# A change to a kernel

A Trainium2 kernel in raw Bass. Each change is traced through the code before it is run; then its result is given, and at the end why.

## The inputs

From the reference program:

~~~python
D_MODEL = 1024
BATCH = 1
SEQ = 512
DEPTH = 2
GRID_W = 64
CTX_LEN = 256
HEAD_DIM = 64
N_HEADS_A = 8
N_KV_A = 2
N_HEADS_B = 8
N_HEADS_C = 8
N_KV_C = 2
MIX_WIDTH = HEAD_DIM * (N_HEADS_A + N_HEADS_B + N_HEADS_C)
Q_BLOCK = 128
NB_ROWS = 8
NB_COLS = 16
WINDOW = 128
ROPE_THETA = 10000.0
EPS = 1e-6
IN_SIZES = (
    N_HEADS_A * HEAD_DIM, N_KV_A * HEAD_DIM, N_KV_A * HEAD_DIM,
    N_HEADS_B * HEAD_DIM, N_HEADS_B * HEAD_DIM, N_HEADS_B * HEAD_DIM,
    N_HEADS_C * HEAD_DIM, N_KV_C * HEAD_DIM, N_KV_C * HEAD_DIM,
    MIX_WIDTH,
)
IN_WIDTH = sum(IN_SIZES)
N_EVEN = (DEPTH + 1) // 2
N_ODD = DEPTH // 2
RNN_WIDTH = D_MODEL // 2
LRU_HEADS = 8
LRU_HEAD_DIM = RNN_WIDTH // LRU_HEADS
LRU_CONV = 4
LRU_C = 8.0
LRU_A_MIN = 0.9
LRU_A_MAX = 0.999
HYENA_WIDTH = D_MODEL // 2
HYENA_ORDER = 2
HYENA_SHORT_CONV = 3
FILTER_EMB = 33
FILTER_HIDDEN = 64
HYENA_DECAY_TARGET = 1e-2
HYENA_FAST_PCT = 0.3
HYENA_SLOW_PCT = 1.5
HYENA_SHIFT = 0.05
CONF_KERNEL = 31
N_MOD = 6
def setup_inputs(seed=0):
    out = dict(first_inputs(seed))
    for name, value in second_inputs(seed + 1).items():
        if name != "x":
            out[name + "_2"] = value
    return out
def setup_inputs(seed=0):
    import zlib
    import numpy as np
    out = dict(_drawn_inputs(seed))
    spreads = {}
    factors = {'q_norm_a': 8.0,
     'k_norm_a': 8.0,
     'rpb_b': 8.0,
     'sink_c': 8.0,
     'conv_a_b_2': 3.457,
     'lru_br_2': 64.0,
     'lru_bi_2': 38.52,
     'conv_b_b_2': 7.634,
     'cf_b1_2': 8.0,
     'cf_dw_b_2': 8.0,
     'cf_ln_g_2': 2.8,
     'cf_ln_b_2': 33.04,
     'cf_b2_2': 24.26,
     'norm2_g_2': 2.72}
    for name, (base, spread) in spreads.items():
        noise = np.random.default_rng([zlib.crc32(name.encode()), seed]).standard_normal(out[name].shape)
        drawn = base * np.exp(spread * noise) if base else spread * noise
        out[name] = __import__('jax').numpy.asarray(drawn.astype(out[name].dtype))
    for name, factor in factors.items():
        out[name] = (out[name] * factor).astype(out[name].dtype)
    return out
~~~

## The kernel

This version passes the check below. Parts that the changes do not touch are left out, as marked.

~~~python
import numpy as np
import concourse.bass as bass
from concourse import mybir
from contextlib import ExitStack
P = 128
D = 1024
KT = D // P
N = 512
NC = 256
NA = N + NC
TT = N // P
DEPTH = 2
HD = 64
GRID_W = 64
ROWS = N // GRID_W
N_EXPERTS = 16
CAP = 2 * N // N_EXPERTS
EPS = 1e-6
RING = 4
RING_MORE = 2
UNIT = 2048
MASKED = -1e30
PAIRS = [("B", j) for j in range(4)] + [("A", j) for j in range(4)] + [("C", j) for j in range(4)]
LRU_BEFORE = [0, 3, 5, 8]
HYENA_UNITS = ["window", "dft_in", "dft_out"]
TAPS = ROWS - 1
# ... lines 27 to 51 left out
NEAR_FROM = {0: 0, 1: 64, 2: 192, 3: 320, 6: 384}
BIAS_N = 6 * P
MOD_UNITS = 4
FIRST_STEPS = 2
# ... lines 56 to 59 left out
MODS_DONE = [sum(MOD_ROWS[x][0] <= g for x, _ in MOD_OPS) for g in range(4)]
ROW_DONE = [sum(x <= row for x, _ in MOD_OPS) for row in range(len(MOD_ROWS))]
STEPS = [6 * len(PAIRS), TT * len(PAIRS)]
SECOND_VECTORS = 3
def mod_step(x):
# ... lines 65 to 71 stand in the diff
        return [("mm", i, what, part, k) for part in range(parts) for k in range(KT)]
    def by_tokens(tiles):
        return [("vt", i, t, k) for t in tiles for k in range(KT)]
    if kind == "B":
        out = through("k", 2) + through("q", parts) + through("v", 2)
# ... lines 77 to 88 left out
    if kind == "C":
        return out + gates[:KT] + [("rope_q", i)] + gates[KT:] if parts == 2 else out + gates + [("rope_q", i)]
    if parts == 2:
        return out + gates[:KT] + [("norm_q", i)] + gates[KT:] + [("rope_q", i)]
    return out + [("norm_q", i)] + gates + [("rope_q", i)]
def weight(item):
# ... lines 95 to 111 stand in the diff
            at = min(int(done * tiles / total), tiles - 1)
            done += weight(item)
            if item[0].startswith(("norm_", "rope_")):
                least = min(at + (before is not None and before >= at), tiles - 1)
            at = max(at, least)
            before = at
# ... lines 118 to 124 stand in the diff
        if n >= 0:
            order.append(("T", n))
            at = n + (STEPS[0] if layer else 0)
# ... lines 128 to 134 stand in the diff
            order.append(("E", n + 1))
        if layer == 0 and n == MODS_SECOND:
            order.append(("vectors", 1))
        order += todo
        if n >= 0:
            if not slots[n]:
                order.append(("clock", 2))
            order.append(("O", n))
    return steps, order
MODS_SECOND = 7 * 6 - 1
def unit_order():
    first = [("ada", 0, u) for u in range(MOD_UNITS * FIRST_STEPS)]
# ... lines 147 to 153 stand in the diff
    first += [("w_in_2", 0, u) for u in range(10)]
    first += [(table, 0, 0) for table in HYENA_UNITS]
    first += [("w_out_2", 0, u) for u in range(4)]
    second = [("cf_w1", 0, u) for u in range(8)] + [("cf_w2", 0, u) for u in range(4)]
    return first, second
PRODUCTS = [(1, "X"), (2, "Z"), (6, "X"), (5, "Y"), (7, "X"), (3, "Y"), (4, "X")]
OUT_TILES = 6
SQUARES_BEFORE = {"attention": [KT, 2 * KT], "even": 4 * KT}
class Count:
# ... lines 163 to 165 left out
        self.seen = {}
# ... lines 167 to 169 left out
    def next(self, name, k=1):
        self.seen[name] = self.seen.get(name, 0) + k
        return self.value(self.seen[name], self.per.get(name, 0))
# ... lines 173 to 181 left out
    def next_unit(self, k=1):
        self.units += k
        return self.units - 1
    def next_pj(self):
        self.pj_bank = 1 - self.pj_bank
        self.pj += 1
        return self.use_pj(self.pj_bank)
# ... lines 189 to 210 left out
def build(nc, A):
# ... lines 212 to 215 left out
    first_units, second_units = unit_order()
    MOE_UNITS = 24
    MOE_PAIRS = N_EXPERTS // 2
    MOE_ALL = MOE_UNITS * MOE_PAIRS
    MOE_RING = 16
# ... lines 221 to 224 left out
    with ExitStack() as ctx:
        def sb(name, shape):
            return ctx.enter_context(nc.sbuf_tensor(name, shape, F))
        def pb(name, shape):
            return ctx.enter_context(nc.psum_tensor(name, shape, F))
        W = sb("W", [P, RING + RING_MORE, UNIT])
        MODV = W[:, RING, :].rearrange("p (c k) -> p c k", c=2)
        MODW = W[:, RING + 1, :].rearrange("p (s k) -> p s k", s=2)
        XC = sb("XC", [P, KT, NA])
        HT = sb("HT", [P, KT, NA])
# ... lines 235 to 243 left out
        ARENA_N = 24000
        ARENA_AND_RS = sb("ARENA", [P, ARENA_N + NA])
        ARENA = ARENA_AND_RS[:, 0:ARENA_N]
        RS = ARENA_AND_RS[:, ARENA_N:]
        BIG = [pb(f"BIG{s}", [P, 1024]) for s in range(2)]
        PT = pb("PT", [P, 1024])
        PJ = [pb(f"PJ{s}", [P, 512]) for s in range(2)]
        MODP = PJ[1]
        def const(name, a=0, n=None):
            n = n if n is not None else dict(CONSTS)[name]
            return CONST[:, COFF[name] + a:COFF[name] + a + n]
# ... lines 255 to 275 left out
        at = Arena()
        U = at(12, NA)
        Q_AT = at.at
        Q = at(2, NA)
        K = at(2, NA)
        V = at(2, 7, P)
        SQT = at(NA)
        GATE_T = at(NA)
        SG = at(2, NA)
# ... lines 285 to 287 left out
        ROPE_AT = at.at
# ... lines 289 to 291 left out
        at = Arena()
# ... lines 293 to 301 left out
        LT = at(NA)
# ... lines 303 to 309 left out
        at.at = lru_start
# ... lines 311 to 320 left out
        at.at = hyena_tail
# ... lines 322 to 330 left out
        FILT_W = FILT_W3[0:65, :].rearrange("p (o w n) -> p o w n", o=2, w=2)
# ... lines 332 to 337 left out
        at = Arena()
        CU = at(KT, N)
        CY = at(KT, N)
# ... lines 341 to 343 left out
        at = Arena()
        HTOK = at(TT, D)
        XS = at(KT, P)
        HX = at(D)
# ... lines 348 to 353 left out
        PROBS = at(TT, N_EXPERTS)
        SLOT = at(TT, N_EXPERTS + 2)
        MAX8 = at(8)
        SMALL = at(16)
# ... lines 358 to 361 left out
        at.at = conformer_end
# ... lines 363 to 380 left out
        def sem(name):
            return ctx.enter_context(nc.semaphore(name))
        consts_loaded = sem("consts_loaded")
        x_loaded = sem("x_loaded")
        ctx2_loaded = sem("ctx2_loaded")
        unit_loaded = [sem(f"unit_loaded{s}") for s in range(RING)]
# ... lines 387 to 397 left out
        rs_ready = sem("rs_ready")
        h_scaled = sem("h_scaled")
        h_ready = sem("h_ready")
        qk_squared = sem("qk_squared")
        qk_rs = sem("qk_rs")
# ... lines 403 to 408 stand in the diff
        max_ready = sem("max_ready")
        probs_exp = sem("probs_exp")
        probs_scaled = sem("probs_scaled")
        t_filled = sem("t_filled")
# ... lines 413 to 418 left out
        o_read = sem("o_read")
# ... lines 420 to 463 left out
        probs_ready = sem("probs_ready")
        slots_ready = sem("slots_ready")
        logits_exp = sem("logits_exp")
        onehot_ready = sem("onehot_ready")
# ... lines 468 to 473 stand in the diff
            return TOKEN_SUMS[:, x, 0:OUT_TILES * n].rearrange("p (k n) -> p k n", n=n)
        def weight_sum(pair, x):
            if pair == 0:
                return FIRST_WEIGHT_SUMS[:, x, :]
# ... lines 478 to 506 left out
        def by_columns(tokens):
            return tokens.rearrange("p (r c) -> p c r", c=GRID_W)
# ... lines 509 to 514 left out
        def token_tile(t):
            first = t // 2 + 2 * P * (t % 2)
            return slice(first, first + 2 * P - 1, 2)
        block = ctx.enter_context(nc.Block())
# ... lines 519 to 521 left out
        def _(sp):
# ... lines 523 to 579 left out
            for u in range(len(second_units)):
                n = ring_base[0] + u
                before = moe_base[0] + MOE_ALL - (MOE_RING - u if u < RING else RING - u)
# ... lines 583 to 590 left out
        def _(pool):
# ... lines 592 to 597 left out
            def load_mod_rows(x):
                if x >= 2:
                    pool.wait_ge(mod_made, ROW_DONE[x - 2])
                pool.dma_start(MODW[:, x % 2, :], A["mod_rows"][x]).then_inc(mod_loaded[x % 2], 16)
            def load_mod_vectors(which):
                if which == 1:
                    pool.wait_ge(mod_made, MODS_DONE[1])
                pool.dma_start(MODV, A["mod_vectors"][which]).then_inc(mod_vectors_loaded, 16)
            def free_at(x):
                return max(mod_step(y) for y, (row, _) in enumerate(MOD_OPS) if row == x)
# ... lines 608 to 613 stand in the diff
            for layer in range(DEPTH):
                pool.dma_start(ROUTER[:, layer * KT * N_EXPERTS:(layer + 1) * KT * N_EXPERTS], A["router"][layer]).then_inc(router_loaded, 16)
# ... lines 616 to 623 stand in the diff
                else:
                    load_mod_vectors(1)
            pool.wait_ge(h_scaled, 4 * KT)
            pool.dma_start(XC[:, :, N:NA], A["ctx2"]).then_inc(ctx2_loaded, 16)
            pool.wait_ge(mod_made, len(MOD_OPS))
            pool.dma_start(W[:, RING, :], A["lru"]).then_inc(lru_w_loaded, 16)
            pool.dma_start(W[:, RING + 1, :], A["filt_w3"]).then_inc(filt_w_loaded, 16)
            pool.wait_ge(h_ready, KT * 6)
            pool.dma_start(FSMALL, A["filt_small"]).then_inc(hyena_loaded, 16)
        @block.tensor
        def _(pe):
            me = Count()
            unit = {"n": 0, "open": 0}
            def mm(out, lhsT, rhs, start, stop, skip=False):
                ins = pe.matmul(out, lhsT, rhs, start=start, stop=stop, skip_group_check=skip)
                if unit["open"]:
                    assert not (start and stop)
                    ins.then_inc(unit_used, unit["open"])
                    unit["open"] = 0
                return ins
            def next_unit():
                n = unit["n"]
                unit["n"] += 1
                pe.wait_ge(unit_loaded[n % RING], 16 * (n // RING + 1))
                return W[:, n % RING, :]
            def unit_done():
                unit["open"] += 1
# ... lines 651 to 742 left out
            def next_pj():
                use = me.next_pj()
                if use[1]:
                    pe.wait_ge(pj_free[use[0]], use[1])
                return use
            def attention(layer):
                steps, order = schedule(layer)
                nq = NA if layer == 0 else N
                k_ready, q_ready, v_ready, raw_use, buf_of, weights = {}, {}, {}, {}, {}, {}
                units_through = {}
                steps_before = me.steps
# ... lines 754 to 760 stand in the diff
                    if what == "mm":
                        _, i, which, part, k = item
                        if (part, k) == (0, 0) and which in ("k", "q"):
                            weights[which] = next_unit().rearrange("p (k n) -> p k n", k=KT)
                            if which == "k":
# ... lines 766 to 773 left out
                        if which == "k" and i == 0:
                            pe.wait_ge(h_ready, me.next("h_ready"))
                        last = mm(PJ[use[0]][:, 0:b - a], w[:, k, cols], HT[:, k, a:b], k == 0, k == KT - 1)
                        if k == KT - 1:
                            last.then_inc(pj_filled, 1)
                            raw_use[which, i] = use
                            if PAIRS[i][0] == "B":
# ... lines 781 to 786 stand in the diff
                            use = next_pj()
                        last = mm(PJ[use[0]][:, t % 4 * P:t % 4 * P + P], HT[:, k, t * P:t * P + P],
                                  weights["k"][:, k, P:2 * P], k == 0, k == KT - 1)
                        if k == KT - 1 and t in (3, 5):
                            last.then_inc(pj_filled, 1)
                        if k == KT - 1 and t == 5:
                            unit_done()
# ... lines 794 to 805 stand in the diff
                        pe.wait_ge(qk_squared, me.next("qk_squared"))
                        for a, b in ((0, N), (N, NA if what == "norm_k" else nq)):
                            if b > a:
                                use = next_pj()
                                pe.matmul(PJ[use[0]][:, 0:b - a], const("blk"), SQT[:, a:b],
                                          start=True, stop=True).then_inc(pj_filled, 1)
                    elif what.startswith("rope_"):
                        if PAIRS[x][0] == "A":
                            pe.wait_ge(qk_normed, me.next("qk_normed"))
                        else:
                            raw = raw_use[what[5:], x]
                            pe.wait_ge(pj_free[raw[0]], raw[1] + 1)
                        src = K[:, kv % 2, 0:N] if what == "rope_k" else Q[:, x % 2, 0:N]
                        use = next_pj()
                        pe.matmul(PJ[use[0]][:, 0:N], const("rot"), src, start=True, stop=True)\
                            .then_inc(pj_filled, 1)
# ... lines 822 to 827 left out
                    elif what == "S":
# ... lines 829 to 841 left out
                        if t < TT and kind == "B":
                            starts = [NEAR_FROM[tile] for tile in NEAR_TILES[t]]
                            pieces = [(starts[0], 2 * P)] if starts[1] == starts[0] + P else [(y, P) for y in starts]
                            for y, (start, width) in enumerate(pieces):
                                for h in range(2):
                                    rows = slice(HD * h, HD * h + HD)
# ... lines 848 to 850 left out
                        elif t < TT:
                            a, b = (0, TT) if kind == "A" else (max(t - 1, 0), min(t + 1, TT - 1) + 1)
                            for h in range(2):
                                rows = slice(HD * h, HD * h + HD)
                                pe.matmul(BIG[h][:, N - (b - a) * P:N], Q[rows, i % 2, t * P:t * P + P],
                                          keys[rows, a * P:b * P], start=True, stop=True)
                        for h in range(2):
                            rows = slice(HD * h, HD * h + HD)
                            pe.matmul(BIG[h][:, N:NA], Q[rows, i % 2, t * P:t * P + P], keys[rows, N:NA],
                                      start=True, stop=True).then_inc(scores_filled, 1)
                    elif what in ("T", "T2"):
                        i, t = steps[x]
                        tiles = prob_tiles(PAIRS[i][0], t)
# ... lines 864 to 880 left out
                    elif what == "O":
# ... lines 882 to 889 left out
                        tiles = key_tiles(kind, t)
# ... lines 891 to 1025 left out
                                                    HY[:, c, token_tile(2 * half + t)], const("ident"))
# ... lines 1027 to 1126 left out
            def experts(layer):
# ... lines 1128 to 1198 left out
                def expert_pair(done, last_pair):
# ... lines 1200 to 1244 left out
                    for t in range(TT):
                        ins = pe.transpose(PT[:, t * P:t * P + P],
# ... lines 1247 to 1262 left out
                    for f in range(KT):
                        ins = pe.transpose(PT[:, f * P:f * P + P], HX[:, of_tile(f)], const("ident"))
# ... lines 1265 to 1327 left out
        def _(act):
# ... lines 1329 to 1346 left out
            def root_of_mean(n, summed=False):
                if not summed:
                    k_use = me.next_big()
                    act.wait_ge(big_filled, me.fills(k_use))
                    act.activation(RS[:, 0:n], BIG[k_use % 2][:, 0:n], ACT.Copy).then_inc(big_free[k_use % 2], 1)
                k_use = me.next_big()
                act.wait_ge(big_filled, me.fills(k_use))
                act.activation(RS[:, 0:n], BIG[k_use % 2][:, 0:n], ACT.Ln, bias=EPSC[:, 0:1],
                               scale=1.0 / (D if summed else 32 * D))\
                    .then_inc(big_free[k_use % 2], 1)
                act.wait_ge(big_free[k_use % 2], me.over(k_use))
                act.activation(RS[:, 0:n], RS[:, 0:n], ACT.Exp, scale=-0.5).then_inc(rs_ready, 1)
            def shift_all(n, shift):
                for c, (a, b) in enumerate(((0, N), (N, n))):
                    for k in range(KT if b > a else 0):
                        act.wait_ge(h_scaled, me.next("h_scaled"))
                        act.activation(HT[:, k, a:b], HT[:, k, a:b], ACT.Identity, bias=shift(k, c)).then_inc(h_ready, 1)
            def attention(layer):
# ... lines 1365 to 1371 stand in the diff
                        _, i, which, part, k = item
                        if which == "k" and (part, k) == (0, 0):
                            kv += 1
                        if k == 0:
                            use = me.next_pj()
# ... lines 1377 to 1381 left out
                        act.wait_ge(pj_filled, use[2])
                        src = PJ[use[0]][:, 0:b - a]
                        if which == "g":
                            act.activation(GATE_T[:, a:b], src, ACT.Tanh, scale=0.5).then_inc(gate_tanh, 1)
                            continue
                        dst = {"k": K[:, kv % 2, :], "q": Q[:, i % 2, :], "v": SQT}[which]
                        scale = HD ** -0.5 if which == "q" and kind != "A" else 1.0
                        out = dst[:, a:b]
                        if kind == "B" and part == 0:
                            out, src = out.rearrange("p (c r) -> p c r", r=ROWS), by_columns(src)
                        act.activation(out, src, ACT.Copy, scale=scale).then_inc(pj_free[use[0]], 1)
                        if kind == "A" and b == n:
                            if which == "q" and j == 0:
# ... lines 1395 to 1400 stand in the diff
                    elif what == "v_tokens":
                        me.next_pj()
                        me.next_pj()
                    elif what.startswith("norm_"):
                        n = NA if what == "norm_k" else nq
                        scale, bias = (1.0 / HD, 0) if what == "norm_k" else (1.0, 1)
                        for a, b in ((0, N), (N, n)):
                            if b > a:
                                use = me.next_pj()
                                act.wait_ge(pj_filled, use[2])
                                act.activation(SQT[:, a:b], PJ[use[0]][:, 0:b - a], ACT.Ln,
                                               bias=EPSC[:, bias:bias + 1], scale=scale)\
                                    .then_inc(pj_free[use[0]], 1)
                        act.wait_ge(pj_free[use[0]], use[1] + 1)
# ... lines 1415 to 1421 stand in the diff
                            me.next("qk_normed")
                    elif what.startswith("rope_"):
                        me.next_pj()
                    elif what == "E":
                        i, t = steps[x]
# ... lines 1427 to 1453 left out
            def square(raw):
                k_use, dst, n = raw
                act.wait_ge(pj_free[k_use[0]], k_use[1] + 1)
                act.activation(SQT[:, 0:n], dst[:, 0:n], ACT.Square).then_inc(qk_squared, 1)
                act.preload_act_table_set("natural_log_exp_and_others")
# ... lines 1459 to 1559 left out
            def conformer():
# ... lines 1561 to 1591 left out
                uses = list(range(me.big, me.big + KT))
# ... lines 1593 to 1669 left out
        def _(dve):
# ... lines 1671 to 1690 left out
            def add_squares(n, m, before):
                if m >= 2:
                    dve.wait_ge(squares, before + m)
                    ins = dve.tensor_tensor(HT[:, m - 1, 0:n], HT[:, m - 1, 0:n], HT[:, m - 2, 0:n], ALU.add)
# ... lines 1695 to 1698 left out
            def norm(n, weight, group, scale_chunk, dst, done, summed=False):
# ... lines 1700 to 1705 left out
                for c in range(2 if n > N else 1):
                    a, b = (0, N) if c == 0 else (N, NA)
                    for k in range(KT):
                        factor = COEF[:, c * KT + k:c * KT + k + 1] if group is not None else weight[:, k:k + 1]
                        dve.scalar_tensor_tensor(dst[:, k, a:b], XC[:, k, a:b], factor, RS[:, a:b],
                                                 ALU.mult, ALU.mult).then_inc(done, 1)
            def add_gated(n, gates, before, tiles=range(KT)):
                for m in tiles:
                    k_use = me.next_big()
                    dve.wait_ge(big_filled, me.fills(k_use))
                    for c in range(2 if n > N else 1):
                        a, b = (0, N) if c == 0 else (N, NA)
                        ins = dve.scalar_tensor_tensor(XC[:, m, a:b], BIG[k_use % 2][:, a:b], gates(m, c),
# ... lines 1719 to 1728 stand in the diff
                        _, i, which, part, k = item
                        if which == "k" and (part, k) == (0, 0):
                            kv += 1
                        if k == 0:
                            use = me.next_pj()
                        if k == KT - 1 and which == "g":
                            a, b = (0, N) if part == 0 else (N, NA)
                            dve.wait_ge(gate_tanh, me.next("gate_tanh"))
                            dve.scalar_tensor_tensor(SG[:, i % 2, a:b], GATE_T[:, a:b], 1.0,
                                                     PJ[use[0]][:, 0:b - a], ALU.add, ALU.mult)\
                                .then_inc(pj_free[use[0]], 1)
                    elif what == "vt":
                        if item[2] in (0, 4) and item[3] == 0:
# ... lines 1742 to 1750 stand in the diff
                        dve.wait_ge(qk_rs, me.next("qk_rs"))
                        dst, n, w = (K[:, kv % 2, :], NA, "kn") if what == "norm_k" else (Q[:, x % 2, :], nq, "qn")
                        dve.scalar_tensor_tensor(dst[:, 0:n], dst[:, 0:n], vec(w, layer), SQT[:, 0:n],
                                                 ALU.mult, ALU.mult).then_inc(qk_normed, 1)
                        dve.wait_ge(qk_normed, me.next("qk_normed"))
                    elif what.startswith("rope_"):
                        dst = K[:, kv % 2, 0:N] if what == "rope_k" else Q[:, x % 2, 0:N]
                        use = me.next_pj()
                        dve.wait_ge(pj_filled, use[2])
# ... lines 1760 to 1762 left out
                        dve.tensor_tensor(ROPE_T, PJ[use[0]][:, 0:N], const("sin"), ALU.mult)\
                            .then_inc(pj_free[use[0]], 1)
                        link(dve.tensor_tensor(dst, dst, const("cos"), ALU.mult))
                        dve.wait_ge(pj_free[use[0]], use[1] + 1)
                        dve.tensor_tensor(dst, dst, ROPE_T, ALU.add).then_inc(qk_roped, 1)
# ... lines 1768 to 1798 left out
                dve.wait_ge(o_read, me.steps)
                outputs_from_products(layer, nq)
            def weight_sums_of(layer, pair):
                at = out_units[layer] + 2 * pair
                for n in (at, at + 1):
                    dve.wait_ge(unit_loaded[n % RING], 16 * (n // RING + 1))
# ... lines 1805 to 1808 left out
                dve.tensor_tensor(s2, s1, a[:, 0:half], ALU.subtract).then_inc(weight_sums, 1)
                dve.wait_ge(weight_sums, me.next("weight_sums"))
                dve.tensor_tensor(s3, a[:, 0:half], b[:, 0:half], ALU.subtract)
                dve.tensor_tensor(s4, a[:, half:2 * half], s2, ALU.subtract).then_inc(weight_sums, 1)
                me.next("weight_sums")
            out_units = [first_units.index(("w_out", layer, 0)) for layer in range(DEPTH)]
# ... lines 1815 to 1820 stand in the diff
                        parts = [(n, min(nq, N), 0), (N, nq, 1)] if nq > N else [(n, nq, 0)]
                    for a, b, c in parts:
                        off = n if second else 0
                        ins = dve.scalar_tensor_tensor(XC[:, m, a:b], source[:, a - off:b - off], mod(layer, 2, m, c),
                                                       XC[:, m, a:b], ALU.mult, ALU.add)
                    ins.then_inc(products_read, 1)
                def read(pair, position):
                    m = 2 * pair
                    source = product_banks(me, pair)[PRODUCTS[position][1]]
                    dve.wait_ge(products_filled, products_through(layer, pair, position + 1))
                    if position:
                        dve.wait_ge(products_read, products_through(layer, pair, position))
                    add(m + (position in (3, 4, 6)), position in (2, 3, 4, 5), source)
                    if position in (5, 6):
                        dve.wait_ge(products_read, products_through(layer, pair, position + 1))
                        add_squares(nq, m + position - 5, before)
                early, late = U[:, 0:OUT_TILES, :], U[:, OUT_TILES:, :]
                t1, t2, t3, t4 = (token_sum(x, n) for x in range(4))
# ... lines 1839 to 1852 left out
            def values(kv, part, use, tiles=6):
                dve.wait_ge(pj_filled, use[2])
                a, b = (0, 4) if part == 0 else (4, tiles)
                dve.tensor_copy(V[:, kv % 2, a:b, :].rearrange("p a b -> p (a b)"), PJ[use[0]][:, 0:(b - a) * P])\
                    .then_inc(pj_free[use[0]], 1)
            def maximum(layer, i, h, t, c):
# ... lines 1859 to 1861 left out
                if kind == "B" and t < TT:
# ... lines 1863 to 1865 left out
                    a, _ = score_span(kind, t)
                    ins = dve.tensor_tensor(out[:, a:N], out[:, a:N],
# ... lines 1868 to 1883 left out
            def convolve(dst, raw, n, taps, weight, bias):
                link(dve.tensor_scalar(dst, raw[:, 0:n], weight(0), bias, ALU.mult, ALU.add))
                for j in range(1, taps):
                    ins = dve.scalar_tensor_tensor(dst, raw[:, j:j + n], weight(j), dst, ALU.mult, ALU.add)
# ... lines 1888 to 1890 left out
            def even_layer():
# ... lines 1892 to 1943 left out
                def lru_scans(t):
                    for d in range(2):
# ... lines 1946 to 1948 left out
                        if d == 0:
                            link(dve.tensor_tensor_scan(h[:, N:NA], a[:, N:NA], LT[:, N:NA], 0.0, ALU.mult, ALU.add))
                            ins = dve.tensor_tensor_scan(h[:, 0:N], a[:, 0:N], LT[:, 0:N], h[:, NA - 1:NA],
# ... lines 1952 to 2226 left out
    half = HD // 2
# ... lines 2228 to 2267 left out
def lay_out(x):
# ... lines 2269 to 2305 left out
                   np.cumsum([0, 512, 128, 128, 512, 512, 512, 512, 128, 128])))
    def pair_cols(i):
        kind, j = PAIRS[i]
        base = {"A": 0, "B": 512, "C": 1024}[kind]
        heads = (2 * j, 2 * j + 1) if kind == "B" else (j, j + 4)
# ... lines 2311 to 2321 stand in the diff
            mixed = pair_cols(i)
            own = mixed - {"A": 0, "B": 512, "C": 1024}[kind]
            w_in_units.append(np.concatenate([off["q" + kind] + own, off["gate"] + mixed]))
    out_rows = np.concatenate([pair_cols(i) for i in range(12)])
    order2 = np.concatenate([np.arange(512, 1024), np.arange(512), np.arange(1024, 2560)])
# ... lines 2327 to 2357 left out
    first, second = unit_order()
# ... lines 2359 to 2407 left out
~~~

## The check

Each version is built for the chip and then run in the instruction-level simulator with its race detector on. The run must end, and the outputs must be finite and agree with the reference within bounds. A version can fail by a data race, a semaphore race, a deadlock, NaN or inf, wrong values, a read of memory that it has not written, or a refusal by the build. The simulator fills memory that was never written with NaN and refuses most reads of bytes that still belong to an earlier tile.

## Change 1, to the kernel above

~~~diff
--- before.py
+++ after.py
@@ -65,7 +65,51 @@
     first = sum(g < 2 for g, _ in (MOD_ROWS[y] for y, _ in MOD_OPS))
     late = SECOND_VECTORS if x >= first else 0
     return late + x * (sum(STEPS) - SECOND_VECTORS - 1) // len(MOD_OPS)
+BLOCK_PRODUCTS = [1, 2, 6, 5, 7, 3, 4]
+BLOCK_K = KT // 2
+BLOCK_N = NA // 2
+def by_blocks(i, which, first=0, end=len(BLOCK_PRODUCTS)):
+    return [("block", i, which, position, k) for position in range(first, end) for k in range(BLOCK_K)]
+def inserted_by_blocks(i):
+    kind, j = PAIRS[i]
+    out = []
+    if i == 0:
+        out += [("mm", i, what, part, k) for what in ("k", "v") for part in range(2) for k in range(KT)]
+    elif kind == "B":
+        out += by_blocks(i, "kv")
+    elif kind == "A" and j == 0:
+        out += by_blocks(i, "kv", 0, 6) + [("square", i, "k")] + by_blocks(i, "kv", 6)
+        out += [("next", i), ("v_tokens", i), ("norm_k", i)]
+    elif j == 0:
+        out += by_blocks(i, "kv") + [("next", i), ("v_tokens", i)]
+    if kind == "A":
+        out += by_blocks(i, "qg", 0, 6) + [("square", i, "q")] + by_blocks(i, "qg", 6) + [("norm_q", i)]
+    else:
+        out += by_blocks(i, "qg")
+    out.append(("tanh", i))
+    if i == 0:
+        return out + [("v_tokens", i), ("gate", i)]
+    if j == 0 and kind != "B":
+        out.append(("rope_k", i))
+    return out + [("next", i)] + ([("gate", i), ("v_tokens", i)] if kind == "B" else [("rope_q", i), ("gate", i)])
+def block_slots(i, tiles):
+    todo = inserted_by_blocks(i)
+    early = BLOCK_K if PAIRS[i - 1][0] != "B" else 0
+    room = tiles if PAIRS[i][0] == "B" else tiles - 1
+    total, done, least, before = sum(weight(x) for x in todo[early:]), 0, 0, 0
+    out = [(-1, item) for item in todo[:early]]
+    for item in todo[early:]:
+        at = max(min(int(done * room / total), room - 1), least)
+        done += weight(item)
+        if item[0] == "next":
+            least = before + 1
+            continue
+        out.append((at, item))
+        before = at
+    return out
 def inserted(layer, i):
+    if layer == 0:
+        return inserted_by_blocks(i)
     kind, j = PAIRS[i]
     parts = 2 if layer == 0 else 1
     def through(what, parts):
@@ -95,17 +139,29 @@
     what = item[0]
     if what == "mm":
         return 2 if item[3] == 0 else 1
-    return {"vt": 0.5, "v_tokens": 2.5, "norm_k": 3, "norm_q": 3, "rope_k": 2, "rope_q": 2}[what]
+    return {"block": 1.5, "square": 0, "tanh": 0, "gate": 0, "next": 0, "vt": 0.5, "v_tokens": 2.5, "norm_k": 3, "norm_q": 3, "rope_k": 2, "rope_q": 2}[what]
 def late_transposes(layer, i, t):
     kind = PAIRS[i][0]
     keys = 2 if t >= TT else {"A": 6, "B": 4, "C": min(t + 1, TT - 1) - max(t - 1, 0) + 3}[kind]
     return 2 * keys > 8
+def filler(item):
+    if item[0] == "mm":
+        return item[4] < KT - 1
+    return item[0] == "vt" or item[0] == "block" and item[4] < BLOCK_K - 1
+def begins_unit(item):
+    if item[0] == "mm":
+        return item[2] in ("k", "q") and item[3:] == (0, 0)
+    return item[0] == "block" and item[3:] == (0, 0)
 def schedule(layer):
     tiles = 6 if layer == 0 else TT
     steps = [(i, t) for i in range(len(PAIRS)) for t in range(tiles)]
     last = len(steps) - 1
     slots = {n: [] for n in range(-1, last + 1)}
     for i in range(1, len(PAIRS)):
+        if layer == 0:
+            for at, item in block_slots(i, tiles):
+                slots[(i - 1) * tiles - 1 + at].append(item)
+            continue
         todo = inserted(layer, i)
         total, done, least, before = sum(weight(x) for x in todo), 0, 0, None
         for item in todo:
@@ -118,7 +174,7 @@
             slots[(i - 1) * tiles - 1 + at].append(item)
     order = inserted(layer, 0)
     if layer == 0:
-        order.insert(order.index(("mm", 0, "q", 0, 0)), ("vectors", 0))
+        order.insert(order.index(("block", 0, "qg", 0, 0)), ("vectors", 0))
     for n in range(-1, last + 1):
         if n + 1 <= last:
             order.append(("S", n + 1))
@@ -128,7 +184,7 @@
             order += [("mod", x) for x in range(len(MOD_OPS)) if mod_step(x) == at]
         todo = list(slots[n])
         if n >= 0 and late_transposes(layer, *steps[n]):
-            if todo and todo[0][0] == "mm" and todo[0][4] < KT - 1 or todo and todo[0][0] == "vt":
+            if todo and filler(todo[0]):
                 order.append(todo.pop(0))
             order.append(("T2", n))
         if n + 1 <= last:
@@ -147,7 +203,7 @@
     for layer in range(DEPTH):
         u = 0
         for item in schedule(layer)[1]:
-            if item[0] == "mm" and item[2] in ("k", "q") and item[3:] == (0, 0):
+            if begins_unit(item):
                 first.append(("w_in", layer, u))
                 u += 1
         first += [("w_out", layer, m) for m in range(KT)]
@@ -403,6 +459,9 @@
         qk_normed = sem("qk_normed")
         qk_roped = sem("qk_roped")
         gate_tanh = sem("gate_tanh")
+        gated = sem("gated")
+        token_blocks = sem("token_blocks")
+        weights_added = sem("weights_added")
         pj_filled = sem("pj_filled")
         pj_free = [sem("pj_free0"), sem("pj_free1")]
         scores_filled = sem("scores_filled")
@@ -468,6 +527,48 @@
         gates_ready = sem("gates_ready")
         out_ready = sem("out_ready")
         out_stored = sem("out_stored")
+        BLOCK_TOKENS = XC[:, :, :].rearrange("p a b -> p (a b)")\
+            .rearrange("p (x k n) -> p x k n", x=4, n=BLOCK_N)
+        ADDED = ARENA_AND_RS[:, ROPE_AT + N:ROPE_AT + N + 3 * BLOCK_K * P]\
+            .rearrange("p (x k n) -> p x k n", x=3, n=P)
+        def block_uses():
+            units, me, n = [], Count(), -1
+            for item in schedule(0)[1]:
+                what = item[0]
+                if what == "O":
+                    n = item[1] + 1
+                elif what == "mm" and item[4] == 0:
+                    me.next_pj()
+                elif what == "block" and item[4] == 0:
+                    if item[3] == 0:
+                        units.append([])
+                    units[-1].append((me.next_pj()[2], n))
+                elif what == "v_tokens" or what.startswith("norm_"):
+                    me.next_pj()
+                    me.next_pj()
+                elif what.startswith("rope_"):
+                    me.next_pj()
+            return units
+        def block_parts(i, which, dst, src, half):
+            a = half * BLOCK_N
+            if PAIRS[i][0] != "B" or which == "g":
+                return [(dst[:, a:a + BLOCK_N], src[:, 0:BLOCK_N])]
+            rows = BLOCK_N // GRID_W
+            grid = dst[:, 0:N].rearrange("p (c r) -> p c r", r=ROWS)
+            if half == 0:
+                return [(grid[:, :, 0:rows], by_columns(src[:, 0:BLOCK_N]))]
+            n = N - BLOCK_N
+            return [(grid[:, :, rows:ROWS], by_columns(src[:, 0:n])), (dst[:, N:NA], src[:, n:BLOCK_N])]
+        def block_target(i, which, kv, tile):
+            if tile == 0:
+                return which[0], K[:, kv % 2, :] if which == "kv" else Q[:, i % 2, :]
+            if which == "qg":
+                return "g", SG[:, i % 2, :]
+            return "v", raw_values(i)
+        def raw_values(i):
+            return SQT if PAIRS[i][0] == "B" else GATE_T
+        def block_scale(i, which):
+            return HD ** -0.5 if which == "qg" and PAIRS[i][0] != "A" else 1.0
         TOKEN_SUMS = ARENA[:, Q_AT:Q_AT + 4 * OUT_TILES * (NA // 2)].rearrange("p (x n) -> p x n", x=4)
         FIRST_WEIGHT_SUMS = HT[:, 4:8, :]
         def token_sum(x, n):
@@ -608,6 +709,28 @@
             def bias_free_at(n):
                 layer, h = divmod(n, 8)
                 return (STEPS[0] if layer else 0) + (h // 2) * (STEPS[layer] // len(PAIRS)) + TT - 1
+            first_block_unit = first_units.index(("w_in", 0, 1))
+            def weights_of(u):
+                n = first_block_unit + u
+                w = W[:, n % RING, :].rearrange("p (k n) -> p k n", k=KT)
+                return n, [w[:, r * BLOCK_K:r * BLOCK_K + BLOCK_K, c * P:c * P + P] for c in range(2) for r in range(2)]
+            def add_weights(u):
+                n, (a11, a12, a21, a22) = weights_of(u)
+                pool.wait_ge(unit_loaded[n % RING], 16 * (n // RING + 1))
+                if u:
+                    pool.wait_ge(pj_filled, uses[u - 1][3][0])
+                else:
+                    pool.wait_ge(h_scaled, 2 * KT)
+                pool.tensor_tensor(ADDED[:, 0], a21, a22, ALU.add).then_inc(weights_added, 1)
+                pool.wait_ge(weights_added, 4 * u + 1)
+                pool.tensor_tensor(ADDED[:, 1], ADDED[:, 0], a11, ALU.add).then_inc(weights_added, 1)
+                pool.tensor_tensor(a21, a21, a11, ALU.add).then_inc(weights_added, 1)
+            def add_last_weights(u):
+                n, (a11, a12, a21, a22) = weights_of(u)
+                pool.wait_ge(weights_added, 4 * u + 2)
+                if u:
+                    pool.wait_ge(pj_filled, uses[u - 1][5][0])
+                pool.tensor_tensor(ADDED[:, 2], ADDED[:, 1], a12, ALU.add).then_inc(weights_added, 1)
             load_mod_vectors(0)
             for n in range(BIAS_SLOTS):
                 load_bias(n)
@@ -616,8 +739,20 @@
             jobs = [(free_at(x - 2) if x >= 2 else -1, 1, x) for x in range(len(MOD_ROWS))]
             jobs += [(bias_free_at(n - BIAS_SLOTS), 0, n) for n in range(BIAS_SLOTS, 8 * DEPTH)]
             jobs.append((mod_step(MODS_DONE[1] - 1), 2, 0))
+            uses = block_uses()
+            for u in range(len(uses)):
+                jobs.append((uses[u - 1][3][1] if u else -1, 3, u))
+                jobs.append((uses[u - 1][5][1] if u else -1, 4, u))
+            jobs.append((uses[-1][6][1], 5, 0))
             for _, what, x in sorted(jobs):
-                if what == 0:
+                if what == 3:
+                    add_weights(x)
+                elif what == 4:
+                    add_last_weights(x)
+                elif what == 5:
+                    pool.wait_ge(pj_filled, uses[-1][6][0])
+                    pool.dma_start(XC[:, :, :], A["x0"]).then_inc(x_loaded, 16)
+                elif what == 0:
                     load_bias(x)
                 elif what == 1:
                     load_mod_rows(x)
@@ -754,7 +889,7 @@
                 output_in = [0, 0]
                 if layer:
                     me.next("probs_exp", 2)
-                kv = -1
+                kv = block_unit = -1
                 use = None
                 for item in order:
                     what, x = item[0], item[1]
@@ -781,6 +916,46 @@
                                 (k_ready if which == "k" else q_ready)[i] = ("use", use)
                             if which in ("v", "g") and b == (NA if which == "v" else nq):
                                 unit_done()
+                    elif what == "block":
+                        _, i, which, position, k = item
+                        if (position, k) == (0, 0):
+                            block_w = next_unit().rearrange("p (k n) -> p k n", k=KT)
+                            block_unit += 1
+                            if which == "kv":
+                                kv += 1
+                            else:
+                                buf_of[i] = kv % 2
+                        product = BLOCK_PRODUCTS[position]
+                        if k == 0:
+                            use = next_pj()
+                            if product in (6, 7, 3):
+                                pe.wait_ge(weights_added, 4 * block_unit + {6: 2, 7: 3, 3: 4}[product])
+                            if block_unit == 0 and product in (6, 7, 4):
+                                pe.wait_ge(token_blocks, {6: 2, 7: 3, 4: 4}[product])
+                        lower = BLOCK_K + k
+                        if product == 1:
+                            lhsT, rhs = block_w[:, k, 0:P], HT[:, k, 0:BLOCK_N]
+                        elif product == 2:
+                            lhsT, rhs = block_w[:, lower, 0:P], HT[:, lower, 0:BLOCK_N]
+                        elif product == 3:
+                            lhsT, rhs = ADDED[:, 2, k, :], HT[:, lower, BLOCK_N:NA]
+                        elif product == 4:
+                            lhsT, rhs = block_w[:, lower, P:2 * P], BLOCK_TOKENS[:, 3, k, :]
+                        elif product == 7:
+                            lhsT, rhs = block_w[:, k, P:2 * P], BLOCK_TOKENS[:, 2, k, :]
+                        else:
+                            lhsT, rhs = ADDED[:, product - 5, k, :], BLOCK_TOKENS[:, product - 5, k, :]
+                        last = mm(PJ[use[0]][:, 0:BLOCK_N], lhsT, rhs, k == 0 and product in (1, 2, 5),
+                                  k == BLOCK_K - 1, skip=product in (6, 7, 3, 4))
+                        if k == BLOCK_K - 1:
+                            last.then_inc(pj_filled, 1)
+                            if product == 3:
+                                raw_use[which[0], i] = use
+                                if PAIRS[i][0] == "B":
+                                    (k_ready if which == "kv" else q_ready)[i] = ("use", use)
+                            if product == 4:
+                                raw_use[which[1], i] = use
+                                unit_done()
                     elif what == "vt":
                         _, i, t, k = item
                         if k == 0 and t % 4 == 0:
@@ -794,12 +969,13 @@
                             v_ready[i] = use
                     elif what == "v_tokens":
                         pe.wait_ge(pj_free[raw_use["v", x][0]], raw_use["v", x][1] + 1)
-                        for tiles in (range(4), (4, 5, 6)):
+                        near = PAIRS[x][0] == "B"
+                        for tiles in (range(4), range(4, 7 if near else 6)):
                             use = next_pj()
                             for t in tiles:
-                                token = NEAR_FROM[t] if t in NEAR_FROM else t * P
+                                token = NEAR_FROM[t] if near and t in NEAR_FROM else t * P
                                 last = pe.transpose(PJ[use[0]][:, t % 4 * P:t % 4 * P + P],
-                                                    SQT[:, token:token + P], const("ident"))
+                                                    raw_values(x)[:, token:token + P], const("ident"))
                             last.then_inc(pj_filled, 1)
                         v_ready[x] = use
                     elif what.startswith("norm_"):
@@ -1365,7 +1541,8 @@
                 steps, order = schedule(layer)
                 nq = NA if layer == 0 else N
                 kv = -1
-                waiting = None
+                waiting, raw_use, outputs = None, {}, 0
+                TILES = nq // P
                 for item in order:
                     what, x = item[0], item[1]
                     if what == "mm":
@@ -1395,6 +1572,48 @@
                                 waiting = (use, dst, n)
                             else:
                                 square((use, dst, n))
+                    elif what == "block":
+                        _, i, which, position, k = item
+                        if which == "kv" and (position, k) == (0, 0):
+                            kv += 1
+                        if k == 0:
+                            use = me.next_pj()
+                        product = BLOCK_PRODUCTS[position]
+                        if k < BLOCK_K - 1:
+                            continue
+                        if product == 4:
+                            use_of_gates = use
+                        if product == 3:
+                            raw_use[which[0], i] = use
+                        if product not in (1, 6, 5, 4):
+                            continue
+                        tile, half = {1: (0, 0), 6: (0, 1), 5: (1, 1), 4: (1, 0)}[product]
+                        of, dst = block_target(i, which, kv, tile)
+                        if product == 5:
+                            if of == "g" and i >= 2:
+                                assert outputs >= (i - 1) * TILES
+                                act.wait_ge(o_read, (i - 1) * TILES)
+                            if of == "v" and PAIRS[i][0] != "B":
+                                act.wait_ge(gated, me.seen["gated"])
+                        act.wait_ge(pj_filled, use[2])
+                        scale = -1.0 if tile else block_scale(i, which)
+                        for out, src in block_parts(i, of, dst, PJ[use[0]], half):
+                            ins = act.activation(out, src, ACT.Copy, scale=scale)
+                        ins.then_inc(pj_free[use[0]], 1)
+                    elif what == "square":
+                        _, i, which = item
+                        if me.seen.get("qk_normed"):
+                            act.wait_ge(qk_normed, me.seen["qk_normed"])
+                        square((raw_use[which, i], K[:, kv % 2, :] if which == "k" else Q[:, i % 2, :], NA))
+                    elif what == "tanh":
+                        act.wait_ge(pj_free[use_of_gates[0]], use_of_gates[1] + 1)
+                        if me.seen.get("gated"):
+                            act.wait_ge(gated, me.seen["gated"])
+                        act.activation(GATE_T, SG[:, x % 2, :], ACT.Tanh, scale=0.5).then_inc(gate_tanh, 1)
+                    elif what == "gate":
+                        me.next("gated")
+                    elif what == "O":
+                        outputs += 1
                     elif what == "vt":
                         if item[2] in (0, 4) and item[3] == 0:
                             me.next_pj()
@@ -1415,7 +1634,7 @@
                         act.activation(SQT[:, 0:n], SQT[:, 0:n], ACT.Exp, scale=-0.5).then_inc(qk_rs, 1)
                         if what == "norm_q":
                             act.preload_act_table(ACT.Tanh)
-                        if what == "norm_k":
+                        if what == "norm_k" and layer:
                             act.wait_ge(qk_normed, me.next("qk_normed"))
                             square(waiting)
                         else:
@@ -1719,10 +1938,24 @@
                                                        XC[:, m, a:b], ALU.mult, ALU.add)
                     ins.then_inc(big_free[k_use % 2], 1)
                     add_squares(n, m, before)
+            def block_tokens():
+                dve.wait_ge(h_ready, 2 * KT)
+                b11, b12 = HT[:, 0:BLOCK_K, 0:BLOCK_N], HT[:, 0:BLOCK_K, BLOCK_N:NA]
+                b21, b22 = HT[:, BLOCK_K:KT, 0:BLOCK_N], HT[:, BLOCK_K:KT, BLOCK_N:NA]
+                t1, t2, t3, t4 = (BLOCK_TOKENS[:, x] for x in range(4))
+                dve.tensor_tensor(t1, b11, b12, ALU.subtract).then_inc(token_blocks, 1)
+                dve.wait_ge(token_blocks, 1)
+                dve.scalar_tensor_tensor(t2, b22, -1.0, t1, ALU.mult, ALU.subtract).then_inc(token_blocks, 1)
+                dve.tensor_tensor(t3, b22, b12, ALU.subtract).then_inc(token_blocks, 1)
+                dve.wait_ge(token_blocks, 2)
+                dve.scalar_tensor_tensor(t4, t2, -1.0, b21, ALU.mult, ALU.subtract).then_inc(token_blocks, 1)
             def attention(layer):
                 steps, order = schedule(layer)
                 nq = NA if layer == 0 else N
                 kv = -1
+                use = None
+                if layer == 0:
+                    block_tokens()
                 for item in order:
                     what, x = item[0], item[1]
                     if what == "mm":
@@ -1742,9 +1975,32 @@
                             use = me.next_pj()
                         if item[2] in (3, 5) and item[3] == KT - 1:
                             values(kv, item[2] // 4, use)
+                    elif what == "block":
+                        _, i, which, position, k = item
+                        if which == "kv" and (position, k) == (0, 0):
+                            kv += 1
+                        if k == 0:
+                            before, use = use, me.next_pj()
+                        product = BLOCK_PRODUCTS[position]
+                        if k < BLOCK_K - 1 or product not in (2, 7, 3):
+                            continue
+                        tile, half = {2: (0, 0), 7: (1, 1), 3: (0, 1)}[product]
+                        of, dst = block_target(i, which, kv, tile)
+                        if product in (2, 7):
+                            dve.wait_ge(pj_free[before[0]], before[1] + 1)
+                        dve.wait_ge(pj_filled, use[2])
+                        scale = -1.0 if tile else block_scale(i, which)
+                        for out, src in block_parts(i, of, dst, PJ[use[0]], half):
+                            ins = dve.scalar_tensor_tensor(out, src, scale, out, ALU.mult, ALU.add)
+                        ins.then_inc(pj_free[use[0]], 1)
+                    elif what == "gate":
+                        dve.wait_ge(gate_tanh, me.next("gate_tanh"))
+                        dve.scalar_tensor_tensor(SG[:, x % 2, :], GATE_T, 1.0, SG[:, x % 2, :],
+                                                 ALU.add, ALU.mult).then_inc(gated, 1)
+                        dve.wait_ge(gated, me.next("gated"))
                     elif what == "v_tokens":
                         values(kv, 0, me.next_pj())
-                        values(kv, 1, me.next_pj(), 7)
+                        values(kv, 1, me.next_pj(), 7 if PAIRS[x][0] == "B" else 6)
                     elif what.startswith("norm_"):
                         for _ in range(2 if what == "norm_k" or layer == 0 else 1):
                             me.next_pj()
@@ -1815,6 +2071,8 @@
             def outputs_from_products(layer, nq):
                 n = nq // 2
                 before = SQUARES_BEFORE["attention"][layer]
+                if layer == 0:
+                    dve.wait_ge(x_loaded, 32)
                 def add(m, second, source):
                     parts = [(0, n, 0)]
                     if second:
@@ -2311,11 +2569,11 @@
         return np.concatenate([base + h * HD + np.arange(HD) for h in heads])
     w_in_units = []
     for item in schedule(0)[1]:
-        if item[0] != "mm" or item[2] not in ("k", "q") or item[3:] != (0, 0):
+        if not begins_unit(item):
             continue
         _, i, what, _, _ = item
         kind, j = PAIRS[i]
-        if what == "k":
+        if what in ("k", "kv"):
             a = j * P if kind == "B" else 0
             w_in_units.append(np.concatenate([off["k" + kind] + a + np.arange(P), off["v" + kind] + a + np.arange(P)]))
         else:
~~~

### Trace

1. Diff inventory, in order.
 - Schedule helpers: seven block products per weight unit (`BLOCK_PRODUCTS = [1, 2, 6, 5, 7, 3, 4]`, 4 k-steps each), `block_slots`, and new items `block`, `square`, `tanh`, `gate`, `next`. Layer 0 only.
 - `weight`, `filler`, `begins_unit`, `schedule`, `unit_order`: the new items get weights and slots; one `w_in` unit per (0,0) block.
 - New semaphores: `gated`, `token_blocks`, `weights_added`.
 - New views: `BLOCK_TOKENS` over XC and `ADDED` over `ARENA_AND_RS`; helpers `block_uses`, `block_parts`, `block_target`.
 - Pool: `add_weights`, `add_last_weights`, reload of x, three new job kinds 3, 4 and 5.
 - PE: block matmuls into PJ[0]/PJ[1]; `v_tokens` source and range.
 - ACT: copies of products 1, 6, 5, 4; square; tanh.
 - DVE: `block_tokens`, adds for products 2, 7, 3; gate; wait on `x_loaded` 32.
 - Host: units chosen by `begins_unit`.

2. Algebra. Let weights a(out tile, K half), tokens b(K half, token half). ADDED0 = a21+a22, ADDED1 = ADDED0+a11, a21 becomes a21+a11, ADDED2 = ADDED1+a12. Tokens are t1 = b11-b12, t2 = -b22-t1, t3 = b22-b12, t4 = -t2-b21. This is the Winograd scheme with the second weight tile negated, undone by `scale = -1.0 if tile`. The upper right is (P1+P6) copied by ACT, plus (P5+P3) from DVE. Tile 1 is -(P5) plus -(P1+P6+P7) on the right and -(P1+P6+P7+P4) on the left. The signs agree.

3. PSUM. Products alternate banks: 1 X, 2 Y, 6 X, 5 Y, 7 X, 3 Y, 4 X. Start is set for 1, 2 and 5 at k = 0, so 6, 7, 4 add onto 1 and 3 adds onto 5. The Trainium skill's PSUM page says a matmul without `first_mm` adds where the bit is set; product 1 and product 5 set columns 0:384 of their banks, and ACT or DVE reads leave the bits alone. `square` is the only item inserted within a block, and it takes no PJ use. `next_pj` waits on `pj_free` before each reuse. This part holds.

4. Token blocks. XC is 8*768 = 6144 words and 4*4*384 = 6144. DVE writes them after `dve.wait_ge(h_ready, 2 * KT)`, behind its own norm reads of XC. PE waits 2, 3, 4 on `token_blocks` for products 6, 7, 4; product 5 follows 6, and t1 is increment 1. Each is covered.

5. Pool counts per unit. `add_weights(u)` makes three increments (ADDED0, ADDED1, a21) and `add_last_weights(u)` makes the fourth. PE waits `4 * block_unit + {6: 2, 7: 3, 3: 4}`. Pool itself, after ADDED0 of unit u, waits `4 * u + 1`. That value assumes 4u earlier increments, which means `add_last_weights(u - 1)` must be issued before `add_weights(u)`. Does the job list give that order?

6. The keys. `jobs.append((uses[u - 1][3][1] if u else -1, 3, u))` and `jobs.append((uses[u - 1][5][1] if u else -1, 4, u))`, executed over `sorted(jobs)`. The second member of a use is n, which `block_uses` starts at -1 and raises only at an "O" item.
 - Pair 0 is `("B", 0)`. `inserted_by_blocks(0)` emits ordinary k and v items, then `by_blocks(0, "qg")`; this is unit 0. `order = inserted(layer, 0)` puts it ahead of everything, so all seven uses of unit 0 have n = -1.
 - Unit 0 jobs: (-1, 3, 0) and (-1, 4, 0).
 - Unit 1 jobs: (uses[0][3][1], 3, 1) = (-1, 3, 1) and (-1, 4, 1).
 - Tuples sort by key, then kind, then x: (-1,3,0), (-1,3,1), (-1,4,0), (-1,4,1).
 So Pool issues `add_weights(0)`, `add_weights(1)`, `add_last_weights(0)`.

7. Running it. `add_weights(0)` brings `weights_added` to 3. `add_weights(1)` waits for its unit, then for `pj_filled` at product 5 of unit 0. PE reaches that: product 6 needs 2, product 5 needs nothing further. Pool then adds ADDED0 of unit 1 and the count becomes 4. Next comes `pool.wait_ge(weights_added, 5)`.

8. Can anything else supply a fifth increment? `weights_added` is a new semaphore and every printed `then_inc(weights_added, 1)` is in these two Pool functions. The missing one is in `add_last_weights(0)`, behind the stuck wait on the same queue. Pool never moves again.

9. What PE does meanwhile. Its wait for product 3 of unit 0 is 4, met by unit 1's ADDED0 instead of ADDED2. It then reads `ADDED[:, 2]` before anything wrote it under that name. Is that a never-written read reported ahead of the hang? ADDED is cut from `ARENA_AND_RS`, not ARENA, and unit 0 waits `h_scaled` 2*KT, the count of DVE's reads of RS; that points to its tail lying over RS, which ACT already filled with finite values. The lines fixing `ROPE_AT` are left out, so the exact overlap is not settled. PE goes on to unit 1, product 6, where it needs 4+2 = 6 and stops too.

10. Later units, for completeness. Pair 1 has 14 products of weight 6 plus 2.5 = 86.5 over 6 slots. Unit 1 position 3 has done = 18, at 1, slot 0; position 5 has done = 30, at 2, slot 1. Unit 1's product 3 and unit 2's product 5 are five products apart, more than one slot holds, so the inversion does not repeat there. The tie is confined to the start, where both are -1.

11. Other places, briefly. The x reload follows position 6 (product 4) of the last unit, the last reader of `BLOCK_TOKENS`, and DVE waits `x_loaded` 32 before using XC. The in-place a21 write precedes product 7's read by the wait on 3. Pool operands are SBUF only, as the engine requires.

12. Weighing. The inversion at units 0 and 1 follows from a plain tuple sort and holds on every schedule: Pool waits for 5 with 4 reached and the remaining increment queued behind it. A stale or NaN read of ADDED2 is possible earlier, but the RS overlap makes it likely finite. The forecast is a deadlock.

Verdict before the run: it deadlocks (chance of passing: 4 in 100).

### Result

The version deadlocked.

~~~text
DeadlockException: Deadlock detected!
simulate(): machine quiescent with 59 timeline(s) still parked — deadlock:
  core 0 I-1084: parked on SemWait { wait: SyncWait { sync_type: semaphore, id: 144, ant_name: Some("weights_added"), wait_mode: sem_ge_imm, wait_value: Some(5), wait_reg: None }, receive_overhead_ns: 35 }
  core 0 I-12017: parked on SemWait { wait: SyncWait { sync_type: semaphore, id: 148, ant_name: Some("scores_filled"), wait_mode: sem_ge_imm, wait_value: Some(3), wait_reg: None }, receive_overhead_ns: 7 }
  core 0 I-16668: parked on SemWait { wait: SyncWait { sync_type: semaphore, id: 123, ant_name: Some("unit_used"), wait_mode: sem_ge_reg, wait_value: None, wait_reg: Some("SP_tmp_86") }, receive_overhead_ns: 0 }
  core 0 I-1768: parked on SemWait { wait: SyncWait { sync_type: semaphore, id: 144, ant_name: Some("weights_added"), wait_mode: sem_ge_imm, wait_value: Some(6), wait_reg: None }, receive_overhead_ns: 29 }
[cut]
~~~

## Trying a fix

Steps 6 to 8 found it: Pool parks on `weights_added` 5, PE on 6. Step 10 missed a repeat: `block_uses` keeps -1 through slot 0, so `(-1, 3, 2)` also sorts before `(-1, 4, 1)`. Ties must alternate both jobs by unit; rekeying unit 0 alone would not suffice.

~~~diff
--- before.py
+++ after.py
@@ -742,12 +742,10 @@
             uses = block_uses()
             for u in range(len(uses)):
-                jobs.append((uses[u - 1][3][1] if u else -1, 3, u))
-                jobs.append((uses[u - 1][5][1] if u else -1, 4, u))
+                jobs.append((uses[u - 1][3][1] if u else -1, 3, 2 * u))
+                jobs.append((uses[u - 1][5][1] if u else -1, 3, 2 * u + 1))
             jobs.append((uses[-1][6][1], 5, 0))
             for _, what, x in sorted(jobs):
                 if what == 3:
-                    add_weights(x)
-                elif what == 4:
-                    add_last_weights(x)
+                    (add_last_weights if x % 2 else add_weights)(x // 2)
                 elif what == 5:
                     pool.wait_ge(pj_filled, uses[-1][6][0])
~~~

Equal keys now sort by unit and by half, and the keys never fall from one unit to the next, so each fourth increment is issued before the next unit's first. Every wait of `4 * u + 1` then counts what it was written for. Bias and modulation jobs keep their places. The remaining risk is a second fault hidden after unit 1, such as an overlap of `ADDED` resting on the omitted `ROPE_AT`; passing is likely. Chance of passing: 77 in 100.

The patched version stopped with an error in the simulator.

~~~text
RuntimeError: Attempt to update semaphore #101 x_loaded in software dma but it must start at 0 and instead its value is 16
~~~

### A second try, on top of the first

The deadlock is gone: job kind 5 sorts after every weight job, so Pool has passed them all, and a fault that the hang hid now shows. The message names `x_loaded`: a software DMA must find its semaphore at 0 at its start, and the value is 16. Pool's `pool.dma_start(XC[:, :, :], A["x0"]).then_inc(x_loaded, 16)` is that DMA. The 16 is from the first load of x, likely issued from another queue in the left-out lines; `dve.wait_ge(x_loaded, 32)` counts both loads on one semaphore. The change's reload line set it off. The repair has to give the reload a semaphore of its own and let DVE wait for 16 there. The first load and its waits then stay as they were. No other Pool DMA in the diff is new.

~~~diff
--- before.py
+++ after.py
@@ -463,4 +463,5 @@
         token_blocks = sem("token_blocks")
         weights_added = sem("weights_added")
+        x_reloaded = sem("x_reloaded")
         pj_filled = sem("pj_filled")
         pj_free = [sem("pj_free0"), sem("pj_free1")]
@@ -750,5 +751,5 @@
                 elif what == 5:
                     pool.wait_ge(pj_filled, uses[-1][6][0])
-                    pool.dma_start(XC[:, :, :], A["x0"]).then_inc(x_loaded, 16)
+                    pool.dma_start(XC[:, :, :], A["x0"]).then_inc(x_reloaded, 16)
                 elif what == 0:
                     load_bias(x)
@@ -2071,5 +2072,5 @@
                 before = SQUARES_BEFORE["attention"][layer]
                 if layer == 0:
-                    dve.wait_ge(x_loaded, 32)
+                    dve.wait_ge(x_reloaded, 16)
                 def add(m, second, source):
                     parts = [(0, n, 0)]
~~~

The new semaphore is at 0 when Pool's DMA first uses it, and 16 is its full completion count, so DVE still waits for the whole reload before it adds to XC. Pool still waits for the last product before overwriting the token blocks. One more semaphore is a small cost. A race or wrong value later in the layer could still show, since the run stopped at the reload, but the printed ordering gives no sign of one. Chance of passing: 81 in 100.

The patched version passed the check.

The pass confirms both repairs together. The run of the first try had already cleared the hang and stopped at the reload. The two patches together cure both faults and give up no part of the change; the patched version was not run on a chip. One wording is too broad: "must find its semaphore at 0 at its start" holds for the first software DMA on a semaphore, since Pool raises `mod_vectors_loaded` twice. The origin of the first 16 was a guess at left-out lines.

## Why change 1 failed

`add_weights(u)` waits on a cumulative count, `4 * u + 1`, whose fourth increment per unit comes from `add_last_weights(u - 1)` on the same in-order queue. So that job must be issued first, and a sort that breaks ties by kind does not ensure it. Before the change Pool had no such jobs. A chip would hang too (not run): the Trainium skill's page on hangs lists unsatisfiable semaphore waits as a cause.

The hang hid a second fault. The Trainium skill's DMA page asks for a dedicated semaphore that is 0 at its first DMA use. The change made the reload of x a Pool DMA on `x_loaded`, which already stood at 16. Without the reload, Pool had no printed DMA on that semaphore.

The trace in hindsight. The forecast was right. Steps 5 to 8 decided it, and the message's 5 and 6 are the values of steps 7 and 9.

Step 3 is false in "`square` is the only item inserted within a block". `schedule` spreads a block's products over slots, so items such as "O", "S" and "T" come between them, as between unit 1's positions 3 and 5. This did not cause the failure, and the patched version passed with the same order.

Step 6 leaves a job out of its list "(-1,3,0), (-1,3,1), (-1,4,0), (-1,4,1)". Unit 1's position 3 lies in slot 0, which comes before the first "O", so its n is -1. Thus (-1,3,2) also sorts before (-1,4,0).

Step 10 is false for the same reason in "the inversion does not repeat there". `add_weights(2)` is ahead of `add_last_weights(1)` too; from `add_weights(3)` on (key 3 against 1) the order is right. Pool stops before this matters.

Step 9's overlap with RS rests on left-out lines. The result shows only that the early `ADDED[:, 2]` read did not stop the run first.

Step 11 checked when the reload runs and what DVE waits for, but not whether Pool's DMA may use `x_loaded` after another load. The first try's run stopped there; the patched version uses `x_reloaded`.

To carry over. When jobs for one in-order queue come from sorting tuples and their waits count cumulative increments on one semaphore, sort the tuples by hand wherever keys can tie, and check that the increments a wait needs from that same queue are issued ahead of it. When a software DMA is added, check that its semaphore is 0 when a software DMA first uses it.
